# A change to a kernel

A Trainium2 kernel in raw Bass. Each change is traced through the code before it is run; then its result is given, and at the end why.

## The inputs

From the reference program:

~~~python
D_MODEL = 1024
BATCH = 1
SEQ = 512
DEPTH = 2
N_A_LAYERS = DEPTH // 2
N_B_LAYERS = DEPTH - N_A_LAYERS
CONV_WIDTH = 3
D_FF = 2816
N_HEADS = 8
QK_NOPE_DIM = 128
QK_ROPE_DIM = 64
V_HEAD_DIM = 128
Q_LORA_RANK = 512
KV_LORA_RANK = 256
ROPE_THETA = 10000.0
RMS_EPS = 1e-6
Q_BLOCK = 128
DEPTH_2 = 1
HEAD_DIM = 64
A_GROUPS = 4
A_WIDTH = A_GROUPS * HEAD_DIM
CHUNK = 128
B_HEADS = 6
B_WIDTH = B_HEADS * HEAD_DIM
DIL_PAIRS = ((128, 1), (512, 4), (2048, 16))
C_HEADS_PER_GROUP = 2
C_GROUPS = len(DIL_PAIRS)
C_HEADS = C_GROUPS * C_HEADS_PER_GROUP
C_WIDTH = C_HEADS * HEAD_DIM
C_DILATIONS = tuple(d for (w, d) in DIL_PAIRS for _ in range(C_HEADS_PER_GROUP))
N_OFFSETS = DIL_PAIRS[0][0] // DIL_PAIRS[0][1] + 1
MIX_WIDTH = A_WIDTH + B_WIDTH + C_WIDTH
IN_WIDTH = 2 * A_WIDTH + 3 * B_WIDTH + 3 * C_WIDTH
EPS = 1e-6
N_MOD = 6
_drawn_inputs = setup_inputs
def setup_inputs(seed=0):
    out = dict(first_inputs(seed))
    for name, value in second_inputs(seed + 1).items():
        if name != "x":
            out[name + "_2"] = value
    return out
def setup_inputs(seed=0):
    import zlib
    import numpy as np
    out = dict(_drawn_inputs(seed))
    spreads = {}
    factors = {'b_mix_norm': 8.0,
     'b_q_norm': 8.0,
     'kv_in_norm': 8.0,
     'kv_norm': 8.0,
     'ffn_norm': 2.939,
     'g_sgu_2': 5.374,
     'conv_b_2': 4.281,
     'b_sp_2': 2.811}
    for name, (base, spread) in spreads.items():
        noise = np.random.default_rng([zlib.crc32(name.encode()), seed]).standard_normal(out[name].shape)
        drawn = base * np.exp(spread * noise) if base else spread * noise
        out[name] = __import__('jax').numpy.asarray(drawn.astype(out[name].dtype))
    for name, factor in factors.items():
        out[name] = (out[name] * factor).astype(out[name].dtype)
    return out
~~~

## The kernel

This version passes the check below. Parts that the changes do not touch are left out, as marked.

~~~python
from contextlib import ExitStack
import numpy as np
import concourse.bass as bass
from concourse import mybir
F32 = mybir.dt.float32
F32R = mybir.dt.float32r
I32 = mybir.dt.int32
BF16 = mybir.dt.bfloat16
ACT = mybir.ActivationFunctionType
ALU = mybir.AluOpType
AX_X = mybir.AxisListType.X
P = 128
D = 1024
KD = D // P
S = 512
D_FF = 2816
FF = D_FF // P
HEADS = 8
NOPE, ROPE, VD = 128, 64, 128
Q_LORA, KV_LORA = 512, 256
KQ, KKV = Q_LORA // P, KV_LORA // P
THETA = 10000.0
EPS = 1e-6
MLA_SCALE = float((NOPE + ROPE) ** -0.5)
HD = 64
A_W, B_W, C_W = 256, 384, 384
GROUPS = A_W // HD
B_HEADS = B_W // HD
QK_SCALE = HD ** -0.5
N_OFFSETS = 129
NEG = -1.0e30
BLK = 8
TILE = BLK * P
RAW = 4
SPL = 2
CONV = 3
def vec_layout():
    at, out = 0, {}
    for name, n in (("a_mix", KD), ("a_conv", CONV * KD), ("b_mix", KD), ("q_norm", KQ), ("kv_in", KD),
                    ("kv_norm", KKV), ("ffn_norm0", KD), ("ffn_norm1", KD), ("ffn_conv0", CONV * 2 * FF),
                    ("ffn_conv1", CONV * 2 * FF), ("final", KD), ("b_ada", 6 * KD), ("g_mix", KD),
                    ("g_ffn", KD), ("ffn_conv2", CONV * 2 * FF), ("conv_b", 2 * FF), ("g_final", KD),
                    ("b_sp", GROUPS), ("inv_freq", 1), ("sin_sign", 1)):
        out[name] = (at, n)
        at += n
    out["width"] = at
    return out
def const_layout():
    at, out = 0, {}
    for name, n in (("ident", P), ("swap", P), ("ones", P), ("tri", P), ("causal_neg", P), ("strict", P),
                    ("strict_neg", P)):
        out[name] = (at, n)
        at += n
    out["width"] = at
    return out
PHASES = (
    ("A_CH", 16, [1]), ("A_B", 8, [1]), ("A_OUT", 8, [1]),
    ("UP0", 2 * FF, [1]), ("DN0", 24, [0, 0, 1]),
    ("DKV", 3, [1]), ("DQ", 4, [1]), ("UKV", 4, [4]), ("UQ", 6, [2]), ("WO", 8, [1]),
    ("UP1", 2 * FF, [1]), ("DN1", 24, [0, 0, 1]),
    ("IN2", 22, [1]), ("OUT2", 8, [1]), ("UP2", 2 * FF, [1]), ("DN2", 24, [0, 0, 1]),
)
def schedule():
    t0, m0, done_t, done_m, steps = {}, {}, [], [], 0
    for name, tiles, ends in PHASES:
        t0[name], m0[name] = len(done_t), len(done_m)
        for i in range(tiles):
            n = ends[i % len(ends)]
            for _ in range(n):
                steps += 1
                done_m.append(steps)
            steps += n == 0
            done_t.append(steps)
    return t0, m0, done_t, done_m
def build(nc, w_tiles, ada_tiles, c_in, x_in, vec_in, const_in, rope_in, mask1_in, mask2_in, gsgu_in, wsp_in, pos_in, out):
    T0, M0, DONE_T, DONE_M = schedule()
    NT = len(DONE_T)
    V = vec_layout()
    C = const_layout()
    ctx = ExitStack()
    with ctx:
        def sb(name, shape, dt=F32, stack=ctx):
            return stack.enter_context(nc.sbuf_tensor(name, shape, dt))
        def sem(name):
            return ctx.enter_context(nc.semaphore(name))
        X = sb("X", [P, KD, S])
        XH = sb("XH", [P, KD, S], F32R)
        XL = sb("XL", [P, KD, S], F32R)
        raw = sb("raw", [P, RAW, TILE])
        WH = [sb(f"WH{i}", [P, TILE], F32R) for i in range(SPL)]
        WL = [sb(f"WL{i}", [P, TILE], F32R) for i in range(SPL)]
# ... lines 92 to 94 left out
        sin_t = sb("sin_t", [P, S])
        rb = sb("rb", [P, S])
        rbl = sb("rbl", [P, S])
        acc = sb("acc", [P, S])
        SQ = sb("SQ", [P, 2, S])
        AT = sb("AT", [P, 2, S])
        RA = sb("RA", [P, S])
        RB = sb("RB", [P, S])
        mask16 = sb("mask16", [P, 2, P], BF16)
        mod = sb("mod", [P, 6 * KD])
        gm = sb("gm", [P, 4, KD])
        epsc = sb("epsc", [P, 1])
        gsgu = sb("gsgu", [P, A_W])
        st = ExitStack()
        CV = sb("CV", [P, KD, S], F32, st)
        MH = sb("MH", [P, KD, S], F32R, st)
        ML = sb("ML", [P, KD, S], F32R, st)
        ada = sb("ada", [P, 2, D], F32, st)
        crow = sb("crow", [P, D], F32, st)
        st.close()
        st = ExitStack()
        HH = sb("HH", [P, FF, S], F32R, st)
        HL = sb("HL", [P, FF, S], F32R, st)
        TG = sb("TG", [P, S + 2], F32, st)
        TU = sb("TU", [P, S + 2], F32, st)
        CG = sb("CG", [P, S], F32, st)
        CU = sb("CU", [P, S], F32, st)
        st.close()
        st = ExitStack()
        QXH = sb("QXH", [P, KD, S], F32R, st)
        QXL = sb("QXL", [P, KD, S], F32R, st)
        st.close()
        st = ExitStack()
        KN = sb("KN", [P, HEADS, S], F32, st)
        VT = sb("VT", [P, HEADS, S], F32, st)
        KR = sb("KR", [P, S], F32, st)
        QN = sb("QN", [P, HEADS, S], F32, st)
        QR = sb("QR", [P, HEADS // 2, S], F32, st)
        stat = sb("stat", [P, 4, 4 * HEADS], F32, st)
        st2 = ExitStack()
        CL = sb("CL", [P, KKV, S], F32, st2)
        CLH = sb("CLH", [P, KKV, S], F32R, st2)
        CLL = sb("CLL", [P, KKV, S], F32R, st2)
        QL = sb("QL", [P, KQ, S], F32, st2)
        st2.close()
        OH = sb("OH", [P, HEADS, S], F32R, st)
        OL = sb("OL", [P, HEADS, S], F32R, st)
        st.close()
        st = ExitStack()
        FT = sb("FT", [P, 12, S], F32, st)
        BV = sb("BV", [P, 4, B_W], F32, st)
        CV0 = sb("CV0", [P, 4, P], F32, st)
        CV12 = sb("CV12", [P, 4, 2 * P], F32, st)
        WS = sb("WS", [P, GROUPS, P], F32, st)
# ... lines 149 to 152 left out
        U = sb("U", [P, 4, A_W], F32, st2)
        VV = sb("VV", [P, 4, A_W], F32, st2)
        VN = sb("VN", [P, 4, A_W], F32, st2)
        YA = sb("YA", [P, 4, A_W], F32, st2)
# ... lines 157 to 159 left out
        ZB = [sb(f"ZB{i}", [P, S], F32, st2) for i in range(4)]
        EB = [sb(f"EB{i}", [P, S], F32, st2) for i in range(2)]
        SP = sb("SP", [P, 8, S], F32, st2)
        WT = [sb(f"WT{i}", [P, S], F32, st2) for i in range(2)]
        st2.close()
        st2 = ExitStack()
        ZC = [sb(f"ZC{i}", [P, S + 2 * P], F32, st2) for i in range(2)]
        PC = [sb(f"PC{i}", [P, S + 2 * P], F32, st2) for i in range(3)]
        PCT = [sb(f"PCT{i}", [P, S + 2 * P], F32, st2) for i in range(2)]
        cstat = sb("cstat", [P, 4, 8], F32, st2)
        st2.close()
        st.close()
        PB = [SQ[:, 0, :], SQ[:, 1, :], RA[:, :], RB[:, :]]
        SB = (4, 5, 2, 3)
        ps = [ctx.enter_context(nc.psum_tensor(f"ps{i}", [P, S], F32)) for i in range(8)]
        MIXED = (ps[7], ps[4])
        s_in = {n: sem(f"s_in_{n}") for n in ("x0", "x1", "x2", "x3", "c", "vec", "const", "rope", "gsgu", "wsp", "mask", "pos")}
        s_raw = [sem(f"s_raw{i}") for i in range(RAW)]
        s_hi = sem("s_hi")
        s_lo = sem("s_lo")
        s_pe = sem("s_pe")
        s_ev = sem("s_ev")
        s_ada_in = [sem(f"s_ada_in{i}") for i in range(2)]
        s_ada = sem("s_ada")
        s_cact = sem("s_cact")
        s_set = sem("s_set")
        s_x = sem("s_x")
        s_sq = sem("s_sq")
        s_acc = sem("s_acc")
        s_sq2 = sem("s_sq2")
        s_acc2 = sem("s_acc2")
        s_ms = sem("s_ms")
        s_ssum = sem("s_ssum")
        s_root = sem("s_root")
        s_rb = sem("s_rb")
# ... lines 195 to 253 left out
        def vcol(name, i):
            first = V[name][0]
            return vec[:, first + i:first + i + 1] if isinstance(i, int) else vec[:, bass.ds(i + first, 1)]
        def cc(name):
            return cst[:, C[name][0]:C[name][0] + C[name][1]]
        def at(t, i):
            return t[:, i, :] if isinstance(i, int) else t[:, bass.ds(i, 1), :].rearrange("p a b -> p (a b)")
        def f32(ap):
            return ap.bitcast(F32)
        ADA_AT = ((0, 1), (2,), (3, 4), (5,))
        NORM_CHUNKS = [KD, KD, KD, KKV, KQ, KD, KD, KD, KD]
        N_A, N_F0, N_KV, N_LK, N_LQ, N_F1, N_FIN, N_F2, N_END = range(9)
        SQ0 = [sum(NORM_CHUNKS[:i]) for i in range(10)]
        E_A, E_F0, E_KV, E_Q, E_F1, E_M2, E_F2 = range(7)
        NB_KV, NB_Q, NB_M2, NB_F2 = 0, KKV, KKV + KQ, KKV + KQ + KD
        AUX_KR, AUX_V, AUX_QR = 0, 1, 1 + HEADS
        AUX_2 = AUX_QR + HEADS // 2
        N_TOK = 2 * (A_W // P) + C_W // P + B_W // P
        AUX_YA = AUX_2 + N_TOK + 2 * (C_W // P)
        BLOCKS_A = 4 * HEADS
        BLOCKS_B = 4 * B_HEADS
        class Chain:
            def __init__(self, eng, s):
                self.eng, self.s, self.n, self.i, self.per = eng, s, 0, None, 0
            def enter(self, i, per):
                self.i, self.per, self.base = i, per, self.n
            def leave(self):
                assert self.n - self.base == self.per, (self.n - self.base, self.per)
                self.n, self.i = self.base, None
            def step(self, ins):
                ins.then_inc(self.s, 1)
                self.n += 1
            def wait(self):
                self.eng.wait_ge(self.s, self.n if self.i is None else self.i * self.per + self.n)
            def link(self, ins):
                self.step(ins)
                self.wait()
        def repeat(eng, times, body, chain=None, per=0, peel=0):
            def one(i):
                if chain:
                    chain.enter(i, per)
                body(i)
                if chain:
                    chain.leave()
            for i in range(peel):
                one(i)
            if times > peel:
                with eng.Fori(peel, times) as i:
                    one(i)
            if chain:
                chain.n += times * per
        @block.sync
        def _(sp):
            def load(t, slot, first=False):
                if not first:
                    sp.wait_ge(s_lo, t - (RAW - 1))
                src = w_tiles[t] if isinstance(t, int) else \
                    w_tiles[bass.ds(t, 1), :, :].rearrange("a p n -> p (a n)")
                sp.dma_start(raw[:, slot, :], src).then_inc(s_raw[slot], 16)
            def load_ada(a, slot, first=False):
                if not first:
                    sp.wait_ge(s_ada, a - 1)
                src = ada_tiles[a] if isinstance(a, int) else \
                    ada_tiles[bass.ds(a, 1), :, :].rearrange("a p n -> p (a n)")
                sp.dma_start(ada[:, slot, :], src).then_inc(s_ada_in[slot], 16)
            for k in range(RAW):
                load(k, k, True)
            def with_ada(i):
                for k in range(RAW):
                    load(i * RAW + (RAW + k), k)
                    for q in ADA_AT[k]:
                        load_ada(i * 6 + q, q % 2, isinstance(i, int) and q < 2)
            n_ada = 6 * KD // 6
            repeat(sp, n_ada, with_ada, peel=1)
            def four(i):
                for k in range(RAW):
                    load(i * RAW + ((n_ada + 1) * RAW + k), k)
            repeat(sp, NT // RAW - n_ada - 1, four)
            for t in range(NT // RAW * RAW, NT):
                load(t, t % RAW)
            for m in range(KD):
                sp.wait_ge(s_fin, m + 1)
                sp.dma_start(out[:, m, :], X[:, m, :]).then_inc(s_out, 16)
            sp.wait_ge(s_out, 16 * KD)
        @block.gpsimd
        def _(pool):
            def lo(t, k):
                pool.wait_ge(s_hi, t + 1)
                nc.gpsimd.tensor_tensor(WL[k % SPL][:, :], raw[:, k, :], f32(WH[k % SPL][:, :]),
                                        ALU.subtract).then_inc(s_lo, 1)
            cut = (T0["IN2"] + RAW) // RAW
            def before(i):
                for k in range(RAW):
                    lo(i * RAW + k, k)
            repeat(pool, cut, before)
            pool.wait_ge(s_in["wsp"], 16)
            nc.gpsimd.affine_select(out=WS[:, :, :], in_=WS[:, :, :], compare_op=ALU.is_ge, fill=0.0, base=0,
                                    pattern=[[0, GROUPS], [1, P]], channel_multiplier=-1).then_inc(s_ws, 1)
            def after(i):
                for k in range(RAW):
                    lo(i * RAW + (cut * RAW + k), k)
            repeat(pool, NT // RAW - cut, after)
            for t in range(NT // RAW * RAW, NT):
                lo(t, t % RAW)
        @block.scalar
        def _(act):
# ... lines 360 to 368 left out
            def hi(t, i=0, per=0):
                slot = t % RAW
                act.wait_ge(s_raw[slot], i * (16 * per // RAW) + 16 * (t // RAW + 1))
                nc.scalar.activation(WH[t % SPL][:, :], raw[:, slot, :], ACT.Copy).then_inc(s_hi, 1)
            def ahead(t, i=0, per=0):
                if not isinstance(i, int) or t + i * per + SPL < NT:
                    act.wait_ge(s_pe, i * per + DONE_T[t])
                    hi(t + SPL, i, per)
            def apart():
                act.wait_ge(s_set, 1)
            def square(n, m, k, src):
                act.wait_ge(s_acc, m + (SQ0[n] - 1))
                nc.scalar.activation(SQ[:, k % 2, :], src, ACT.Square).then_inc(s_sq, 1)
            def root(n, dim, dst):
                act.wait_ge(s_ssum, n + 1 + (n > N_FIN))
                nc.scalar.activation(dst[:, :], ps[4][:, :], ACT.Sqrt, bias=epsc[:, :], scale=1.0 / dim)\
                    .then_inc(s_root, 1)
            def residual(phase, tiles_per_m, gname, n, second=False):
                per = 4 * tiles_per_m
                def body(i):
                    for k in range(4):
                        for j in range(tiles_per_m):
                            ahead(T0[phase] + k * tiles_per_m + j, i, per)
                        m = i * 4 + k
                        act.wait_ge(s_acc, m + (SQ0[n] - 1))
                        act.wait_ge(s_ev, m + (M0[phase] + 1))
                        apart()
                        if gname:
                            nc.scalar.activation(at(XH, m), at(X, m), ACT.Copy, scale=vcol(gname, m))\
                                .then_inc(s_xh, 1)
                        nc.scalar.activation(SQ[:, k % 2, :], at(X, m), ACT.Square).then_inc(s_sq, 1)
                        if second:
                            act.wait_ge(s_acc2, m + 1)
                            apart()
                            nc.scalar.activation(AT[:, k % 2, :], at(X, m), ACT.Square, scale=vcol("final", m))\
                                .then_inc(s_sq2, 1)
                repeat(act, KD // 4, body, peel=KD // 4 if phase == PHASES[-1][0] else 0)
            def up(f, phase, bias):
                def body(i):
                    for j in range(2):
                        t, jj = T0[phase] + 2 * j, i * 2 + j
                        ahead(t, i, 4)
                        act.wait_ge(s_gc, jj + (FF * f + 1))
                        apart()
                        nc.scalar.activation(CG[:, :], CG[:, :], ACT.Silu, bias=vcol("conv_b", jj) if bias else 0.0)\
                            .then_inc(s_sg, 1)
                        ahead(t + 1, i, 4)
                        act.wait_ge(s_h, jj + (FF * f + 1))
                        apart()
                        nc.scalar.activation(at(HH, jj), CU[:, :], ACT.Copy).then_inc(s_hh, 1)
                repeat(act, FF // 2, body)
            act.wait_ge(s_in["vec"], 16)
            for m in range(KD):
                if m % 2 == 0:
                    act.wait_ge(s_in[f"x{m // 2}"], 16)
                nc.scalar.activation(XH[:, m, :], X[:, m, :], ACT.Copy, scale=vcol("a_mix", m)).then_inc(s_xh, 1)
                if m % 2 == 1 and m < 4:
                    hi(m // 2)
            for m in range(KD):
                if m >= 2:
                    act.wait_ge(s_acc, m - 1)
                nc.scalar.activation(SQ[:, m % 2, :], X[:, m, :], ACT.Square).then_inc(s_sq, 1)
            act.wait_ge(s_in["c"], 16)
            nc.scalar.activation(crow[:, :], crow[:, :], ACT.Silu).then_inc(s_cact, 1)
            act.wait_ge(s_set, 1)
            root(N_A, D, rb)
            def a_ch(i):
                for k in range(4):
                    ahead(T0["A_CH"] + k, i, 4)
            repeat(act, 4, a_ch)
            def a_b(i):
                for k in range(4):
                    ahead(T0["A_B"] + k, i, 4)
                    act.wait_ge(s_y, i * 4 + (k + 1))
                    apart()
                    nc.scalar.activation(at(MH, i * 4 + k), CU[:, :], ACT.Copy).then_inc(s_yh, 1)
            repeat(act, 2, a_b)
            residual("A_OUT", 1, "ffn_norm0", N_F0)
            root(N_F0, D, rb)
            up(0, "UP0", False)
            residual("DN0", 3, "kv_in", N_KV)
            root(N_KV, D, rb)
            for m in range(KD):
                nc.scalar.activation(QXH[:, m, :], X[:, m, :], ACT.Copy, scale=vcol("b_mix", m)).then_inc(s_xh, 1)
            for k in range(3):
                ahead(T0["DKV"] + k)
                if k < KKV:
                    act.wait_ge(s_ev, M0["DKV"] + k + 1)
                    square(N_LK, k, k, CL[:, k, :])
            ahead(T0["DQ"])
            root(N_LK, KV_LORA, rbl)
            for m in range(KKV):
                act.wait_ge(s_nb, NB_KV + m + 1)
                nc.scalar.activation(CLH[:, m, :], CL[:, m, :], ACT.Copy, scale=vcol("kv_norm", m)).then_inc(s_lh, 1)
            for k in range(KQ):
                if k > 0:
                    ahead(T0["DQ"] + k)
                act.wait_ge(s_ev, M0["DQ"] + k + 1)
                square(N_LQ, k, k, QL[:, k, :])
            ahead(T0["UKV"])
            root(N_LQ, Q_LORA, rbl)
            for m in range(KQ):
                act.wait_ge(s_nb, NB_Q + m + 1)
                nc.scalar.activation(XH[:, m, :], QL[:, m, :], ACT.Copy, scale=vcol("q_norm", m)).then_inc(s_lh, 1)
            for k in range(1, 4):
                ahead(T0["UKV"] + k)
            for k in range(6):
                ahead(T0["UQ"] + k)
            def head_hi(h):
                act.wait_ge(s_pv, 4 * h + 4)
                nc.scalar.activation(OH[:, h, :], ps[h % 2][:, :], ACT.Copy).then_inc(s_oh, 1)
            for a in range(BLOCKS_A + 1):
                if a < BLOCKS_A:
                    L = (a % 4 + 1) * P
                    if a >= 4:
                        act.wait_ge(s_pt, a - 3)
                    act.wait_ge(s_mx, a + 1)
# ... lines 486 to 489 left out
                if b >= 0:
                    L = (b % 4 + 1) * P
                    act.wait_ge(s_rs, b + 1)
                    nc.scalar.activation(PB[b % 4][:, 0:L], PB[b % 4][:, 0:L], ACT.Copy,
                                         scale=stat[:, 3, b:b + 1]).then_inc(s_pn, 1)
                if a % 4 == 0 and a >= 8:
                    head_hi(a // 4 - 2)
            head_hi(HEADS - 1)
            residual("WO", 1, "ffn_norm1", N_F1)
            root(N_F1, D, rb)
            up(1, "UP1", False)
            residual("DN1", 3, None, N_FIN, second=True)
# ... lines 502 to 505 left out
            act.wait_ge(s_ms, 1)
            nc.scalar.activation(rb[:, :], rb[:, :], ACT.Sqrt).then_inc(s_root, 1)
            nc.scalar.activation(acc[:, :], acc[:, :], ACT.Sqrt, bias=epsc[:, :], scale=1.0 / D).then_inc(s_root, 1)
            def modulated(nb0, shift):
                for m in range(KD):
                    act.wait_ge(s_nb, nb0 + m + 1)
                    nc.scalar.activation(XH[:, m, :], AT[:, m % 2, :], ACT.Identity,
                                         bias=mod[:, shift * KD + m:shift * KD + m + 1]).then_inc(s_xh, 1)
            modulated(NB_M2, 0)
            for k in range(22):
                ahead(T0["IN2"] + k)
                if k == 6:
                    act.wait_ge(s_arg, 1)
# ... lines 519 to 533 left out
            def weight(b):
                N = (b % 4 + 1) * P
                if b >= 2:
                    act.wait_ge(s_bo, b - 1)
                act.wait_ge(s_wa, b + 1)
                nc.scalar.activation(WT[b % 2][:, 0:N], ZB[b % 4][:, 0:N], ACT.Exp).then_inc(s_w, 1)
            def pair_hi(c):
                act.wait_ge(s_bo, 8 * c + 8)
                nc.scalar.activation(XH[:, 2 + c, :], ps[7 - c % 2][:, :], ACT.Copy).then_inc(s_y2h, 1)
            for b in range(BLOCKS_B + 3):
                if b < BLOCKS_B:
                    N = (b % 4 + 1) * P
# ... lines 546 to 548 left out
                    E = EB[b % 2][:, 0:N]
# ... lines 550 to 557 left out
            def class_hi(r):
                act.wait_ge(s_co, 2 * r + 2)
                nc.scalar.activation(XH[:, 5:8, r::4], ps[6 + r % 2][:, 0:3 * P].rearrange("p (c q) -> p c q", c=3),
                                     ACT.Copy).then_inc(s_y2h, 1)
# ... lines 562 to 584 left out
        def _(dve):
# ... lines 586 to 588 left out
            def zero_pads():
                ch.step(v.memset(TG[:, 0:2], 0.0))
                ch.link(v.memset(TU[:, 0:2], 0.0))
            def add_square(n, m, k):
                dve.wait_ge(s_sq, m + (SQ0[n] + 1))
                if not (n == 0 and isinstance(m, int) and m == 0):
                    dve.wait_ge(s_acc, m + SQ0[n])
                v.tensor_tensor(acc[:, :], acc[:, :], SQ[:, k % 2, :], ALU.add).then_inc(s_acc, 1)
            def inverse(n, dst):
                dve.wait_ge(s_root, n + 1 + (n > N_FIN))
                v.reciprocal(dst[:, :], dst[:, :]).then_inc(s_rb, 1)
                dve.wait_ge(s_rb, n + 1)
                ch.link(v.memset(acc[:, :], 0.0))
            def lo_half(dst_h, dst_l, src, g, done_h, sem_l):
                dve.wait_ge(*done_h)
                v.scalar_tensor_tensor(dst_l, src, g, f32(dst_h), ALU.mult, ALU.subtract).then_inc(sem_l, 1)
            def product(M, i=0, per=0):
                dve.wait_ge(s_pe, i * per + DONE_M[M])
            def residual(phase, tiles_per_m, e, gname, n, gate=None, beside=None, second=False):
                per = 4 * tiles_per_m
                def body(i):
                    for k in range(4):
                        m, M = i * 4 + k, M0[phase] + k
                        product(M, i, per)
                        bank = ps[M % 4][:, :]
                        if gate is None:
                            ins = v.tensor_tensor(at(X, m), bank, at(X, m), ALU.add)
                        else:
                            g = gm[:, gate, m:m + 1] if isinstance(m, int) else \
                                gm[:, gate, :][:, bass.ds(m, 1)]
                            ins = v.scalar_tensor_tensor(at(X, m), bank, g, at(X, m), ALU.mult, ALU.add)
                        ins.then_inc(s_ev, 1)
                        if gname:
                            lo_half(at(XH, m), at(XL, m), at(X, m), vcol(gname, m), (s_xh, m + (KD * e + 1)), s_xl)
                        add_square(n, m, k)
                        if second:
                            dve.wait_ge(s_sq2, m + 1)
                            dve.wait_ge(s_acc2, m + 2)
                            v.tensor_tensor(rbl[:, :], rbl[:, :], AT[:, k % 2, :], ALU.add).then_inc(s_acc2, 1)
                        if beside:
                            beside(i, k)
                repeat(dve, KD // 4, body)
            def conv(dst, src, w, j, chunks, last):
                ch.link(v.tensor_scalar(dst, src[:, 2:S + 2], vcol(w, j + 2 * chunks), None, ALU.mult))
                ch.link(v.scalar_tensor_tensor(dst, src[:, 1:S + 1], vcol(w, j + chunks), dst, ALU.mult, ALU.add))
                last(v.scalar_tensor_tensor(dst, src[:, 0:S], vcol(w, j), dst, ALU.mult, ALU.add))
            def up(f, phase, deferred):
                w = f"ffn_conv{f}"
                zero_pads()
                def body(i):
                    for j in range(2):
                        jj = i * 2 + j
                        for half, (pad, dst) in enumerate(((TG, CG), (TU, CU))):
                            M = M0[phase] + 2 * j + half
                            product(M, i, 4)
                            if deferred:
                                ins = v.tensor_tensor(pad[:, 2:S + 2], ps[M % 4][:, :], rb[:, :], ALU.mult)
                            else:
                                ins = v.tensor_copy(pad[:, 2:S + 2], ps[M % 4][:, :])
                            ins.then_inc(s_ev, 1)
                            dve.wait_ge(s_ev, i * 4 + (M + 1))
                            if half == 0:
                                conv(dst[:, :], pad, w, jj, 2 * FF, lambda ins: ins.then_inc(s_gc, 1))
                            else:
                                conv(dst[:, :], pad, w, jj + FF, 2 * FF, ch.link)
                        dve.wait_ge(s_sg, jj + (FF * f + 1))
                        if deferred:
                            ins = v.tensor_tensor(CU[:, :], CU[:, :], CG[:, :], ALU.mult)
                        else:
                            ins = v.scalar_tensor_tensor(CU[:, :], CU[:, :], vcol("conv_b", jj + FF), CG[:, :],
                                                         ALU.add, ALU.mult)
                        ins.then_inc(s_h, 1)
                        dve.wait_ge(s_hh, jj + (FF * f + 1))
                        v.tensor_tensor(at(HL, jj), CU[:, :], f32(at(HH, jj)), ALU.subtract).then_inc(s_hl, 1)
                repeat(dve, FF // 2, body, ch, 10)
            ch.link(v.memset(acc[:, :], 0.0))
            zero_pads()
            for m in range(KD):
                lo_half(XH[:, m, :], XL[:, m, :], X[:, m, :], vcol("a_mix", m), (s_xh, m + 1), s_xl)
            for m in range(KD):
                add_square(N_A, m, m)
            inverse(N_A, rb)
            def adaln(i, q):
                a = i * 6 + q
                dve.wait_ge(s_ada_in[q % 2], i * 48 + 16 * (q // 2 + 1))
                dst = mod[:, a:a + 1] if isinstance(a, int) else mod[:, bass.ds(a, 1)]
                w = ada[:, q % 2, :]
                v.scalar_tensor_tensor(w, w, 1.0, crow[:, :], ALU.mult, ALU.mult, accum_out=dst).then_inc(s_ada, 1)
            dve.wait_ge(s_cact, 1)
            def a_ch(i):
                for k in range(2):
                    for half, dst in enumerate((CG, CU)):
                        M = M0["A_CH"] + 2 * k + half
                        product(M, i, 4)
                        v.tensor_tensor(dst[:, :], ps[M % 4][:, :], rb[:, :], ALU.mult).then_inc(s_ev, 1)
                    dve.wait_ge(s_ev, i * 4 + (M + 1))
                    ch.link(v.tensor_tensor(TG[:, 2:S + 2], CG[:, :], CU[:, :], ALU.mult))
                    conv(at(CV, i * 2 + k), TG, "a_conv", i * 2 + k, KD, ch.link)
                    for q in range(3 * k, 3 * k + 3):
                        adaln(i, q)
            repeat(dve, 4, a_ch, ch, 8)
            def a_b(i):
                for k in range(4):
                    j, M = i * 4 + k, M0["A_B"] + k
                    product(M, i, 4)
                    v.tensor_tensor(CG[:, :], ps[M % 4][:, :], rb[:, :], ALU.mult).then_inc(s_ev, 1)
                    dve.wait_ge(s_ev, i * 4 + (M + 1))
                    v.tensor_tensor(CU[:, :], CG[:, :], at(CV, j), ALU.mult).then_inc(s_y, 1)
                    dve.wait_ge(s_yh, j + 1)
                    v.tensor_tensor(at(ML, j), CU[:, :], f32(at(MH, j)), ALU.subtract).then_inc(s_yl, 1)
                    for q in ADA_AT[k]:
                        adaln(i + 4, q)
            repeat(dve, 2, a_b)
            def ada_beside(i, k):
                for q in ADA_AT[k]:
                    adaln(i + 6, q)
            residual("A_OUT", 1, E_F0, "ffn_norm0", N_F0, beside=ada_beside)
            dve.wait_ge(s_ada, 6 * KD)
            b0 = V["b_ada"][0]
            ch.link(v.tensor_tensor(mod[:, :], mod[:, :], vec[:, b0:b0 + 6 * KD], ALU.add))
# ... lines 709 to 713 left out
            ch.link(v.tensor_tensor(gm[:, 0, :], gm[:, 0, :], vec[:, V["final"][0]:V["final"][0] + KD], ALU.mult))
            inverse(N_F0, rb)
            up(0, "UP0", True)
            residual("DN0", 3, E_KV, "kv_in", N_KV)
            inverse(N_KV, rb)
            def to_aux(aux, M, scale=None, by=None):
                product(M)
                if aux >= 2:
                    dve.wait_ge(s_aux, aux - 1)
                if by is not None:
                    ins = v.tensor_tensor(AT[:, aux % 2, :], ps[M % 4][:, :], by[:, :], ALU.mult)
                elif scale is not None:
                    ins = v.tensor_scalar(AT[:, aux % 2, :], ps[M % 4][:, :], scale, None, ALU.mult)
                else:
                    ins = v.tensor_copy(AT[:, aux % 2, :], ps[M % 4][:, :])
                ins.then_inc(s_ev, 1)
            ropes = [0]
            def rope(aux, dst):
                if ropes[0]:
                    dve.wait_ge(s_qk, ropes[0])
                ropes[0] += 1
                dve.wait_ge(s_aux, aux + 1)
                v.tensor_tensor(RB[:, :], ps[5 + aux % 2][:, :], sin_t[:, :], ALU.mult).then_inc(s_auxev, 1)
                ch.link(v.tensor_tensor(RA[:, :], AT[:, aux % 2, :], cos_t[:, :], ALU.mult))
                dve.wait_ge(s_auxev, aux + 1)
                v.tensor_tensor(dst, RA[:, :], RB[:, :], ALU.add).then_inc(s_qk, 1)
            def take(aux, dst, src=None):
                dve.wait_ge(s_aux, aux + 1)
                v.tensor_copy(dst, ps[5 + aux % 2][:, :] if src is None else src(ps[5 + aux % 2]))\
                    .then_inc(s_auxev, 1)
            for m in range(KD):
                lo_half(QXH[:, m, :], QXL[:, m, :], X[:, m, :], vcol("b_mix", m), (s_xh, KD * E_Q + m + 1), s_xl)
            for k in range(KKV):
                product(M0["DKV"] + k)
                v.tensor_tensor(CL[:, k, :], ps[(M0["DKV"] + k) % 4][:, :], rb[:, :], ALU.mult).then_inc(s_ev, 1)
                add_square(N_LK, k, k)
            to_aux(AUX_KR, M0["DKV"] + KKV, by=rb)
# ... lines 751 to 757 left out
            for k in range(KQ):
                product(M0["DQ"] + k)
                v.tensor_tensor(QL[:, k, :], ps[(M0["DQ"] + k) % 4][:, :], rb[:, :], ALU.mult).then_inc(s_ev, 1)
                add_square(N_LQ, k, k)
            for t in range(HEADS // 2):
# ... lines 763 to 776 left out
            for h in range(HEADS):
                M = M0["UQ"] + h
# ... lines 779 to 790 left out
            def head_lo(h):
                dve.wait_ge(s_oh, h + 1)
                v.tensor_tensor(OL[:, h, :], ps[h % 2][:, :], f32(OH[:, h, :]), ALU.subtract).then_inc(s_ol, 1)
            for a in range(BLOCKS_A + 3):
                if a < BLOCKS_A:
                    L = (a % 4 + 1) * P
# ... lines 797 to 801 left out
                if 0 <= b:
                    L = (b % 4 + 1) * P
# ... lines 804 to 823 left out
            dve.wait_ge(s_ssum, N_FIN + 2)
            v.tensor_tensor(acc[:, :], ps[5][:, :], rb[:, :], ALU.mult).then_inc(s_ms, 1)
            dve.wait_ge(s_root, N_FIN + 2)
            ch.link(v.reciprocal(rbl[:, :], acc[:, :]))
            v.tensor_tensor(rbl[:, :], rbl[:, :], rb[:, :], ALU.mult).then_inc(s_rb, 1)
            dve.wait_ge(s_rb, N_FIN + 1)
            def modulated(e, nb0, row, shift, r):
# ... lines 831 to 843 left out
            def first_result(m):
                v.scalar_tensor_tensor(X[:, m, :], X[:, m, :], vcol("final", m), rb[:, :], ALU.mult, ALU.mult)\
                    .then_inc(s_x, 1)
# ... lines 847 to 852 left out
            def positions():
                dve.wait_ge(s_in["pos"], 16)
                ch.link(v.tensor_copy(rbl[:, :], posi[:, :]))
                ch.link(v.tensor_scalar(rbl[:, :], rbl[:, :], vcol("inv_freq", 0), None, ALU.mult))
            def angle(dst, quarter):
                ch.link(v.tensor_scalar(acc[:, :], rbl[:, :], 1.0 / two_pi, quarter, ALU.mult, ALU.add))
                ch.link(v.tensor_scalar(acc[:, :], acc[:, :], magic, None, ALU.add))
                ch.link(v.tensor_scalar(acc[:, :], acc[:, :], -magic, None, ALU.add))
                ch.link(v.scalar_tensor_tensor(dst[:, :], acc[:, :], -part1, rbl[:, :], ALU.mult, ALU.add))
                ch.link(v.scalar_tensor_tensor(dst[:, :], acc[:, :], -part2, dst[:, :], ALU.mult, ALU.add))
                ch.link(v.scalar_tensor_tensor(dst[:, :], acc[:, :], -part3, dst[:, :], ALU.mult, ALU.add))
                ch.link(v.tensor_scalar(dst[:, :], dst[:, :], quarter * two_pi, limit, ALU.add, ALU.min))
                v.tensor_scalar(dst[:, :], dst[:, :], -limit, None, ALU.max).then_inc(s_arg, 1)
            def in_tile(k):
                M, aux = M0["IN2"] + k, AUX_2 + k
                if k < N_TOK:
                    to_aux(aux, M)
                elif k < N_TOK + 3:
                    to_aux(aux, M, scale=QK_SCALE)
                elif k < N_TOK + 6:
                    to_aux(aux, M)
                else:
                    product(M)
                    v.tensor_scalar(FT[:, k - N_TOK, :], ps[M % 4][:, :], QK_SCALE if k < N_TOK + 9 else 1.0, None,
                                    ALU.mult).then_inc(s_ev, 1)
            def blocks(bank):
                return bank[:, :].rearrange("p (n f) -> p n f", n=4)
# ... lines 880 to 895 left out
            def by_group(t):
                return t.rearrange("p n (g c) -> p (n g) c", g=GROUPS)
            def v_squares():
                dve.wait_ge(s_gelu, 1)
                ch.link(v.tensor_tensor(VN[:, :, :], VV[:, :, :], VV[:, :, :], ALU.mult))
                v.reduce_sum(vst[:, 0, :], by_group(VN[:, :, :]), AX_X).then_inc(s_vs, 1)
            def v_norm():
                dve.wait_ge(s_vr, 1)
                ch.link(v.reciprocal(vst[:, 2, :], vst[:, 1, :]))
                ch.link(v.tensor_tensor(by_group(VN[:, :, :]), by_group(VV[:, :, :]),
                                        vst[:, 2, :].unsqueeze(2).to_broadcast([P, 4 * GROUPS, HD]), ALU.mult))
                dve.wait_ge(s_in["gsgu"], 16)
                v.tensor_tensor(VN[:, :, :], VN[:, :, :], gsgu[:, :].unsqueeze(1).to_broadcast([P, 4, A_W]),
                                ALU.mult).then_inc(s_vn, 1)
            def gating():
                dve.wait_ge(s_mixed, 1)
                dve.wait_ge(s_gelu, 2)
                for g in range(GROUPS):
                    last = v.scalar_tensor_tensor(
                        YA[:, :, g * HD:(g + 1) * HD],
                        MIXED[g // 2][:, (g % 2) * 256:(g % 2) * 256 + 256].rearrange("p (n c) -> p n c", n=4),
                        vcol("b_sp", g), U[:, :, g * HD:(g + 1) * HD], ALU.add, ALU.mult)
                last.then_inc(s_ya, 1)
# ... lines 919 to 940 left out
            def logits(b):
                N = (b % 4 + 1) * P
                dve.wait_ge(s_z, b + 1)
                if b >= 4:
                    dve.wait_ge(s_w, b - 3)
                v.tensor_copy(ZB[b % 4][:, 0:N], ps[b % 2][:, 0:N]).then_inc(s_zb, 1)
            def softplus(b):
                h, kb, N = b // 4, 3 - b % 4, (b % 4 + 1) * P
                sp = SP[:, h % 2 * 4 + kb, :]
                dve.wait_ge(s_ln, b + 1)
                if h >= 2:
                    dve.wait_ge(s_r, 4 * (h - 1))
                ch.link(v.scalar_tensor_tensor(sp[:, kb * P:S], ZB[b % 4][:, 0:N], 0.0, EB[b % 2][:, 0:N],
                                               ALU.max, ALU.add))
                v.tensor_tensor(sp[:, kb * P:kb * P + P], sp[:, kb * P:kb * P + P], cc("strict"), ALU.mult)\
                    .then_inc(s_sp, 1)
            def exponent(b):
                N = (b % 4 + 1) * P
                Z = ZB[b % 4]
                dve.wait_ge(s_r, b + 1)
                ch.link(v.tensor_tensor(Z[:, 0:N], Z[:, 0:N], ps[2 + b % 2][:, 0:N], ALU.subtract))
                v.tensor_tensor(Z[:, 0:P], Z[:, 0:P], cc("strict_neg"), ALU.add).then_inc(s_wa, 1)
            def pair_lo(c):
                dve.wait_ge(s_y2h, 2 + c + 1)
                v.tensor_tensor(XL[:, 2 + c, :], ps[7 - c % 2][:, :], f32(XH[:, 2 + c, :]), ALU.subtract)\
                    .then_inc(s_y2l, 1)
# ... lines 967 to 977 left out
            def class_lo(r):
                dve.wait_ge(s_y2h, 5 + r + 1)
                v.tensor_tensor(XL[:, 5:8, r::4], ps[6 + r % 2][:, 0:3 * P].rearrange("p (c q) -> p c q", c=3),
                                f32(XH[:, 5:8, r::4]), ALU.subtract).then_inc(s_y2l, 1)
            for u in range(8 + 2):
# ... lines 983 to 997 left out
                if 0 <= b:
# ... lines 999 to 1002 left out
                    v.tensor_copy(PCT[b % 2][:, S:S + 2 * P], ps[5][:, 0:2 * P]).then_inc(s_cc, 1)
                if u % 2 == 0 and u >= 6:
                    class_lo((u - 6) // 2)
            class_lo(2)
            class_lo(3)
            residual("OUT2", 1, None, None, N_F2, gate=2)
            inverse(N_F2, rb)
            modulated(E_F2, NB_F2, 1, 3, rb)
            up(2, "UP2", False)
            residual("DN2", 3, None, None, N_END, gate=3)
            inverse(N_END, rb)
            for m in range(KD):
                v.scalar_tensor_tensor(X[:, m, :], X[:, m, :], vcol("g_final", m), rb[:, :], ALU.mult, ALU.mult)\
                    .then_inc(s_fin, 1)
        @block.tensor
        def _(pe):
            mm = nc.tensor.matmul
            def tile_ready(t, i=0, per=0):
                pe.wait_ge(s_lo, i * per + (t + 1))
            def bank_free(M, i=0, per=0):
                if M >= 4:
                    pe.wait_ge(s_ev, i * per + (M - 3))
                elif not isinstance(i, int) or i > 0:
                    pe.wait_ge(s_ev, i * per + (M - 3))
            def dot(bank, t, blk, xh, xl, first, last):
                h = WH[t % SPL][:, blk * P:(blk + 1) * P]
                lo = WL[t % SPL][:, blk * P:(blk + 1) * P]
                mm(bank, h, xh, start=first, stop=False)
                mm(bank, h, xl, start=False, stop=False)
                return mm(bank, lo, xh, start=False, stop=last)
            def wide(t, M, i=0, per=0, before=None, src=(XH, XL)):
                tile_ready(t, i, per)
                bank_free(M, i, per)
                for k in range(KD):
                    if before:
                        before(k)
                    last = dot(ps[M % 4][:, :], t, k, src[0][:, k, :], src[1][:, k, :], k == 0, k == KD - 1)
                last.then_inc(s_pe, 1)
            def inputs(e):
                return lambda k: pe.wait_ge(s_xl, KD * e + k + 1)
            def sum_squares(n):
                pe.wait_ge(s_acc, SQ0[n + 1])
                mm(ps[4][:, :], cc("ones"), acc[:, :], start=True, stop=True).then_inc(s_ssum, 1)
            def a_ch(i):
                start = isinstance(i, int)
                for k in range(4):
                    wide(T0["A_CH"] + k, M0["A_CH"] + k, i, 4, inputs(E_A) if start and k == 0 else None)
                    if start and k == 1:
                        pe.wait_ge(s_in["const"], 16)
                        sum_squares(N_A)
            repeat(pe, 4, a_ch, peel=1)
            def a_b(i):
                for k in range(4):
                    wide(T0["A_B"] + k, M0["A_B"] + k, i, 4)
            repeat(pe, 2, a_b)
            def out_product(phase, src, ready):
                def body(i):
                    for k in range(4):
                        wide(T0[phase] + k, M0[phase] + k, i, 4, ready if k == 0 else None, src)
                repeat(pe, KD // 4, body)
            out_product("A_OUT", (MH, ML), lambda k: pe.wait_ge(s_yl, k + 1))
            def up(f, phase, e, n):
                def body(i):
                    start = isinstance(i, int)
                    for k in range(4):
                        wide(T0[phase] + k, M0[phase] + k, i, 4, inputs(e) if start and k == 0 else None)
                        if start and k == 0 and n is not None:
                            sum_squares(n)
                repeat(pe, FF // 2, body, peel=1)
            def down(f, phase):
                def body(i):
                    for k in range(4):
                        M = M0[phase] + k
                        bank_free(M, i, 4)
                        for j in range(3):
                            t = T0[phase] + 3 * k + j
                            tile_ready(t, i, 12)
                            n = min(BLK, FF - BLK * j)
# ... lines 1081 to 1084 left out
                            last.then_inc(s_pe, 1)
                repeat(pe, KD // 4, body)
            up(0, "UP0", E_F0, N_F0)
            down(0, "DN0")
            def swap(aux, M):
                pe.wait_ge(s_ev, M + 1)
                if aux >= 2:
                    pe.wait_ge(s_auxev, aux - 1)
                mm(ps[5 + aux % 2][:, :], cc("swap"), AT[:, aux % 2, :], start=True, stop=True).then_inc(s_aux, 1)
            def turn(aux, M, strided=False):
                pe.wait_ge(s_ev, M + 1)
                if aux >= 2:
                    pe.wait_ge(s_auxev, aux - 1)
                for n in range(4):
                    src = AT[:, aux % 2, n::4] if strided else AT[:, aux % 2, n * P:(n + 1) * P]
                    last = nc.tensor.transpose(ps[5 + aux % 2][:, n * P:(n + 1) * P], src, cc("ident"))
                last.then_inc(s_aux, 1)
            for k in range(3):
                wide(T0["DKV"] + k, M0["DKV"] + k, before=inputs(E_KV) if k == 0 else None)
                if k == 0:
                    sum_squares(N_KV)
# ... lines 1106 to 1110 left out
            for t in range(HEADS // 2):
                tile_ready(T0["UKV"] + t)
                for j in range(4):
                    M = M0["UKV"] + 4 * t + j
# ... lines 1115 to 1126 left out
            for t in range(6):
                tile_ready(T0["UQ"] + t)
                for j in range(2):
                    M = M0["UQ"] + 2 * t + j
# ... lines 1131 to 1185 left out
            def second_trip(k):
                aux, M = AUX_2 + k, M0["IN2"] + k
                if k < N_TOK:
                    turn(aux, M, strided=k in (5, 6))
                elif k < N_TOK + 6:
                    swap(aux, M)
# ... lines 1192 to 1212 left out
            for b in range(BLOCKS_B + 4):
# ... lines 1214 to 1221 left out
                if 0 <= c < BLOCKS_B:
                    h, kb = c // 4, 3 - c % 4
                    N = S - kb * P
# ... lines 1225 to 1285 left out
def constants():
    C = const_layout()
    i = np.arange(P)
    c = np.zeros((P, C["width"]), np.float32)
    def put(name, a):
        c[:, C[name][0]:C[name][0] + C[name][1]] = a
# ... lines 1292 to 1313 left out
def kernel(**inputs):
# ... lines 1315 to 1318 left out
    def chunks(v):
        v = v.reshape(-1, P)
        return v.T
    V = vec_layout()
# ... lines 1323 to 1334 left out
    def tiles(w, cols=None):
        w = w if cols is None else w[:, cols]
        kc, n = w.shape[0] // P, w.shape[1] // P
        t = w.reshape(kc, P, n, P).transpose(2, 0, 1, 3)
        if kc > BLK:
            pad = -kc % BLK
            t = np.concatenate([t, np.zeros((n, pad, P, P), t.dtype)], axis=1)
        t = t.reshape(-1, BLK, P, P).transpose(0, 2, 1, 3)
        return t.reshape(-1, P, TILE)
    def interleave(*starts):
        firsts, n = starts[:-1], starts[-1]
        return np.concatenate([np.arange(f + j * P, f + (j + 1) * P) for j in range(n) for f in firsts])
# ... lines 1347 to 1373 left out
    aps = {n: nc.dram_tensor(n, v.shape, mybir.dt.from_np(v.dtype), kind="ExternalInput").ap()
           for n, v in arrays.items()}
    out = nc.dram_tensor("out_x", (P, KD, S), F32, kind="ExternalOutput").ap()
# ... lines 1377 to 1381 left out
~~~

## The check

Each version is built for the chip and then run in the instruction-level simulator with its race detector on. The run must end, and the outputs must be finite and agree with the reference within bounds. A version can fail by a data race, a semaphore race, a deadlock, NaN or inf, wrong values, a read of memory that it has not written, or a refusal by the build. The simulator fills memory that was never written with NaN and refuses most reads of bytes that still belong to an earlier tile.

## Change 1, to the kernel above

~~~diff
--- before.py
+++ after.py
@@ -33,6 +33,7 @@
 TILE = BLK * P
 RAW = 4
 SPL = 2
+ADA = 6
 CONV = 3
 def vec_layout():
     at, out = 0, {}
@@ -109,7 +110,7 @@
         CV = sb("CV", [P, KD, S], F32, st)
         MH = sb("MH", [P, KD, S], F32R, st)
         ML = sb("ML", [P, KD, S], F32R, st)
-        ada = sb("ada", [P, 2, D], F32, st)
+        ada = sb("ada", [P, ADA, D], F32, st)
         crow = sb("crow", [P, D], F32, st)
         st.close()
         st = ExitStack()
@@ -179,7 +180,7 @@
         s_lo = sem("s_lo")
         s_pe = sem("s_pe")
         s_ev = sem("s_ev")
-        s_ada_in = [sem(f"s_ada_in{i}") for i in range(2)]
+        s_ada_in = [sem(f"s_ada_in{i}") for i in range(ADA)]
         s_ada = sem("s_ada")
         s_cact = sem("s_cact")
         s_set = sem("s_set")
@@ -312,7 +313,7 @@
                 sp.dma_start(raw[:, slot, :], src).then_inc(s_raw[slot], 16)
             def load_ada(a, slot, first=False):
                 if not first:
-                    sp.wait_ge(s_ada, a - 1)
+                    sp.wait_ge(s_ada, a - (ADA - 1))
                 src = ada_tiles[a] if isinstance(a, int) else \
                     ada_tiles[bass.ds(a, 1), :, :].rearrange("a p n -> p (a n)")
                 sp.dma_start(ada[:, slot, :], src).then_inc(s_ada_in[slot], 16)
@@ -322,7 +323,7 @@
                 for k in range(RAW):
                     load(i * RAW + (RAW + k), k)
                     for q in ADA_AT[k]:
-                        load_ada(i * 6 + q, q % 2, isinstance(i, int) and q < 2)
+                        load_ada(i * ADA + q, q, isinstance(i, int))
             n_ada = 6 * KD // 6
             repeat(sp, n_ada, with_ada, peel=1)
             def four(i):
@@ -431,11 +432,12 @@
             act.wait_ge(s_in["c"], 16)
             nc.scalar.activation(crow[:, :], crow[:, :], ACT.Silu).then_inc(s_cact, 1)
             act.wait_ge(s_set, 1)
-            root(N_A, D, rb)
             def a_ch(i):
                 for k in range(4):
+                    if isinstance(i, int) and k == 2:
+                        root(N_A, D, rb)
                     ahead(T0["A_CH"] + k, i, 4)
-            repeat(act, 4, a_ch)
+            repeat(act, 4, a_ch, peel=1)
             def a_b(i):
                 for k in range(4):
                     ahead(T0["A_B"] + k, i, 4)
@@ -447,30 +449,34 @@
             root(N_F0, D, rb)
             up(0, "UP0", False)
             residual("DN0", 3, "kv_in", N_KV)
+            ahead(T0["DKV"])
             root(N_KV, D, rb)
             for m in range(KD):
                 nc.scalar.activation(QXH[:, m, :], X[:, m, :], ACT.Copy, scale=vcol("b_mix", m)).then_inc(s_xh, 1)
             for k in range(3):
-                ahead(T0["DKV"] + k)
+                if k > 0:
+                    ahead(T0["DKV"] + k)
                 if k < KKV:
                     act.wait_ge(s_ev, M0["DKV"] + k + 1)
                     square(N_LK, k, k, CL[:, k, :])
             ahead(T0["DQ"])
             root(N_LK, KV_LORA, rbl)
+            ahead(T0["DQ"] + 1)
             for m in range(KKV):
                 act.wait_ge(s_nb, NB_KV + m + 1)
                 nc.scalar.activation(CLH[:, m, :], CL[:, m, :], ACT.Copy, scale=vcol("kv_norm", m)).then_inc(s_lh, 1)
             for k in range(KQ):
-                if k > 0:
+                if k > 1:
                     ahead(T0["DQ"] + k)
                 act.wait_ge(s_ev, M0["DQ"] + k + 1)
                 square(N_LQ, k, k, QL[:, k, :])
             ahead(T0["UKV"])
             root(N_LQ, Q_LORA, rbl)
+            ahead(T0["UKV"] + 1)
             for m in range(KQ):
                 act.wait_ge(s_nb, NB_Q + m + 1)
                 nc.scalar.activation(XH[:, m, :], QL[:, m, :], ACT.Copy, scale=vcol("q_norm", m)).then_inc(s_lh, 1)
-            for k in range(1, 4):
+            for k in range(2, 4):
                 ahead(T0["UKV"] + k)
             for k in range(6):
                 ahead(T0["UQ"] + k)
@@ -670,9 +676,9 @@
             inverse(N_A, rb)
             def adaln(i, q):
                 a = i * 6 + q
-                dve.wait_ge(s_ada_in[q % 2], i * 48 + 16 * (q // 2 + 1))
+                dve.wait_ge(s_ada_in[q], i * 16 + 16)
                 dst = mod[:, a:a + 1] if isinstance(a, int) else mod[:, bass.ds(a, 1)]
-                w = ada[:, q % 2, :]
+                w = ada[:, q, :]
                 v.scalar_tensor_tensor(w, w, 1.0, crow[:, :], ALU.mult, ALU.mult, accum_out=dst).then_inc(s_ada, 1)
             dve.wait_ge(s_cact, 1)
             def a_ch(i):
@@ -1047,7 +1053,7 @@
                 start = isinstance(i, int)
                 for k in range(4):
                     wide(T0["A_CH"] + k, M0["A_CH"] + k, i, 4, inputs(E_A) if start and k == 0 else None)
-                    if start and k == 1:
+                    if start and k == 2:
                         pe.wait_ge(s_in["const"], 16)
                         sum_squares(N_A)
             repeat(pe, 4, a_ch, peel=1)
~~~

### Trace

1. The diff, in order.
   - `ADA = 6`. `ada` goes from 2 to 6 slots of D floats, and `s_ada_in` from 2 to 6 semaphores.
   - `load_ada` waits for `a - (ADA - 1)`. `with_ada` uses slot `q`, and every load of the peeled trip is `first`.
   - On the scalar queue, `root(N_A, D, rb)` moves inside `a_ch` to k == 2, with peel=1.
   - `ahead(T0["DKV"])` moves before `root(N_KV)`. `ahead(T0["DQ"] + 1)` moves before the CLH copies, and `ahead(T0["UKV"] + 1)` before the q copies into XH.
   - `adaln` waits on `s_ada_in[q]` for `i * 16 + 16` and reads slot q.
   - On the tensor queue, `sum_squares(N_A)` moves from k == 1 to k == 2.

2. Does the larger `ada` reach live bytes? Offsets within the shared region:
   - First group: CV 0-16K, MH 16-32K, ML 32-48K, ada 48-72K (it was 48-56K), crow 72-76K.
   - Second group: HH 0-44K, HL 44-88K, then TG, TU, CG and CU from 88K up.
   - TG, CG and CU are live during `a_ch`, and crow ends 12K below TG. The second group is larger than the first, so the peak does not grow.

3. Who first overwrites ada and crow? HL does, in `up(0)` on the vector queue. That follows `dve.wait_ge(s_ada, 6 * KD)`, which is 48 completed reductions. Each reduction followed its own load's full count. HH ends at 44K. WS lies at 24+6+2+4 = 36K to 38K, clear of the new bytes. The later CL, QL, OH and OL come phases afterwards. The layout holds.

4. Ring protocol. Trip 0 loads tiles 0-5 into slots 0-5 with no wait, and the slots are empty.
   - Trip 1, q = 0: a = 6 waits `s_ada >= 1`, so tile 0 is consumed.
   - Trip 4, q = 3: a = 27 waits 22, so tiles 0..21 are consumed, and slot 3 held tile 21.
   - Trip 7, q = 5: a = 47 waits 42, so tile 41 is consumed.
   
   `n_ada` = 8, so 48 tiles are loaded.

5. Can increments from two loads mix on one semaphore? The Trainium skill (DMA page) says only the full 16 proves that the data has landed, and that two transfers in flight on one semaphore can mix. Here the second load to slot q is issued only after `s_ada` shows the reduction of the previous tile, which itself waited for the full count. The values are 16 for i = 0, 80 for i = 4 and 128 for i = 7. The calls `adaln(i + 4, q)` and `adaln(i + 6, q)` give rounds 4-5 and 6-7. At most one load is in flight per semaphore.

6. Can the sync queue stall the vector queue? In `a_ch(i)` at k = 0, tiles up to 6i+2 are needed.
   - The sync queue issues 6i+2 after raw load 4i+5, which waits `s_lo >= 4i+2`. The vector queue already has product 4i+1, so that tile's low half exists.
   - The `s_ada` wait is 6i-3, and 6i are done.
   - At k = 1, tile 6i+5 follows raw load 4i+7, which waits `s_lo >= 4i+4`. Product 4i+3 has used that tile.
   
   No cycle exists here.

7. Does moving `root(N_A)` close a cycle? The scalar queue does `hi(0)`, `hi(1)`, then `ahead(0)` (s_pe >= 1, hi(2)) and `ahead(1)` (s_pe >= 2, hi(3)), then root. The tensor queue does wide(0), wide(1) and wide(2), which need s_lo 1, 2 and 3. All of these come before root. For int i = 0, `bank_free` waits for nothing when M < 4. After that `sum_squares` waits s_acc >= 8, which the vector queue reaches before `inverse`. Wide(3) has hi(3). In trip 1, wide(4) waits s_ev >= 1, which follows root and inverse. The order is sound.

8. Values and hazards of that move. `ps[4]` is outside banks 0-3. `acc` is zeroed only after s_root, and hence after s_ssum. `epsc` is still behind `act.wait_ge(s_set, 1)`. With peel=1, trip 0 gives int waits such as 16 * (t // 4 + 1), and the loop covers 1..3. Tiles 2 through 17 each get one hi.

9. `ahead(T0["DKV"])` before root(N_KV). It needs wide(DKV+0), which comes before `sum_squares(N_KV)` on the tensor queue. Its weight tile was prepared during DN0, and its `s_xl` counts come from the vector side of the DN0 residual, whose `s_xh` counts the scalar queue has already issued. The QXH writes over HH still follow root, so they follow the DN0 products.

10. `ahead(T0["DQ"] + 1)` before CLH. Tile DQ+1 = DKV+4 got its hi at `ahead(DKV+2)`. Bank M0[DQ]+1 needs s_ev >= M0[DKV]+1, already given by CL's first evacuation. QXH and QXL come from earlier steps on both queues. The printed `to_aux(AUX_KR)` precedes the normalisation, so a swap placed here would be served. The exact tensor lines are left out.

11. `ahead(T0["UKV"] + 1)` before the q copies is tighter. It waits for all of products M0+4..M0+7.
    - The last needs `bank_free` s_ev >= M0+4, which is the evacuation of tile UKV+0's four products.
    - If the vector queue normalises QL after tile 0, that is met before its low halves wait for `s_lh`.
    - A cycle would need the tensor queue to turn a tile 1 value block before M0+7 while the vector queue already waits for the q copies.
    - Both bodies (the vector `for t in range(HEADS // 2)` and the tensor UKV loop) are left out. No printed line shows that cycle.

12. Were any waits or weight tiles lost by the moves? DKV 0,1,2; DQ 0,1,2,3; and UKV 0,1,2,3 are each called once and in order. WH slot reuse is still guarded by DONE_T[t] for tile t before hi(t+2). The CLH and XH copies keep their `s_nb` waits. Square order against `s_acc` is unchanged.

13. Weighing. The riskiest new access is the reload of `ada[:, q]`, closed by `s_ada >= a - 5`. The moved root is closed by hi(2) preceding it. The one remaining doubt is the UKV+1 wait against unseen lines, a possible hang that nothing printed supports. The forecast is a pass.

Verdict before the run: it passes the check (chance of passing: 80 in 100).

### Result

The version passed the check.

## Why change 1 passed

A near version deadlocked:

~~~text
DeadlockException: Deadlock detected!
simulate(): machine quiescent with 44 timeline(s) still parked — deadlock:
  core 0 I-2220: parked on SemWait { wait: SyncWait { sync_type: semaphore, id: 136, ant_name: Some("s_root"), wait_mode: sem_ge_imm, wait_value: Some(1), wait_reg: None }, receive_overhead_ns: 7 }
  core 0 I-265: parked on SemWait { wait: SyncWait { sync_type: semaphore, id: 116, ant_name: Some("s_hi"), wait_mode: sem_ge_reg, wait_value: None, wait_reg: Some("Pool_tmp_262") }, receive_overhead_ns: 35 }
[cut]
~~~

From that version to this one:

~~~diff
--- before.py
+++ after.py
@@ -433,9 +433,10 @@
             nc.scalar.activation(crow[:, :], crow[:, :], ACT.Silu).then_inc(s_cact, 1)
             act.wait_ge(s_set, 1)
-            root(N_A, D, rb)
             def a_ch(i):
                 for k in range(4):
+                    if isinstance(i, int) and k == 2:
+                        root(N_A, D, rb)
                     ahead(T0["A_CH"] + k, i, 4)
-            repeat(act, 4, a_ch)
+            repeat(act, 4, a_ch, peel=1)
             def a_b(i):
                 for k in range(4):
~~~

The scalar queue both prepares weight tiles and runs `root(N_A, D, rb)`, and it waits in program order. The change moves `sum_squares(N_A)` on the tensor queue behind `wide` for tile 2. That product waits `s_lo >= 3`, so it needs `hi(2)`, which the scalar queue issues only in `ahead(T0["A_CH"])`.

In the near version `root` stood before every `ahead`, so it waited `s_ssum >= 1` and `hi(2)` was never issued. Tile 2's low half then never came, `sum_squares` was never reached, and the ring was closed. With `k == 2` in the peeled trip, `hi(2)` and `hi(3)` precede `root`, so `wide` 2, the sum and `wide` 3 can all run. The earlier kernel kept `root` first safely, because its sum followed tile 1, and `hi(0)` and `hi(1)` come before.

The message fits. I-2220, parked on `s_root` at 1, is likely `inverse(N_A, rb)`. I-265, with a Pool register, waits on `s_hi` and is likely `lo` for tile 2. The scalar and tensor waits are in the part that was cut, so the ring is read from the code. The rule is the code's own queue order and semaphore counts.

The trace in hindsight. The forecast was right. Step 7 decided it: it lists `hi(2)` and `hi(3)` ahead of `root` and has `wide(2)` need s_lo 3, which is exactly the place where the near version stopped. Steps 4 to 6 close the six-slot ring, and their counts stand on a recount: waits 1, 22 and 42, and semaphore values 16, 80 and 128. Steps 10, 11 and 13 rested partly on left-out vector and tensor lines. The pass settles their open doubt about a hang at the `ahead` call for UKV+1 in this version, in the simulator; a chip run is not run.

To carry over. When a reduction is moved later on the tensor queue, list the weight tiles needed before it, and check that the queue that waits for its result has already issued the preparation of each of them.
